# A change to a kernel

A Trainium2 kernel in Tile. Each change is traced through the code before it is run; then its result is given, and at the end why.

## The inputs

From the reference program:

~~~python
D_MODEL = 1024
BATCH = 1
SEQ = 512
DEPTH = 2
N_EVEN = (DEPTH + 1) // 2
N_ODD = DEPTH // 2
POOL_WINDOWS = (2, 4, 8, 16)
POOL_GROUPS = 4
POOL_WIDTH = D_MODEL // 2
POOL_GDIM = POOL_WIDTH // POOL_GROUPS
SGU_GROUPS = 4
SGU_WIDTH = D_MODEL // 2
SGU_GDIM = SGU_WIDTH // SGU_GROUPS
SGU_CHUNK = 128
EVEN_IN = POOL_WIDTH + 2 * SGU_WIDTH
EVEN_MIX = POOL_WIDTH + SGU_WIDTH
NSA_HEADS = 8
NSA_KV_GROUPS = 2
NSA_HPG = NSA_HEADS // NSA_KV_GROUPS
NSA_HEAD_DIM = 64
NSA_WIDTH = NSA_HEADS * NSA_HEAD_DIM
NSA_KV_WIDTH = NSA_KV_GROUPS * NSA_HEAD_DIM
CMP_BLOCK = 32
CMP_STRIDE = 16
CMP_HIDDEN = 128
SEL_BLOCK = 64
SEL_TOPK = 16
WINDOW = 512
Q_BLOCK = 128
FORCE_SCORE = 1.0e4
ROPE_THETA = 500000.0
ROPE_DIM = NSA_HEAD_DIM // 4
RET_HEADS = 4
RET_HEAD_DIM = 128
RET_WIDTH = RET_HEADS * RET_HEAD_DIM
RET_CHUNK = 128
RET_THETA = 10000.0
ODD_IN = NSA_WIDTH + 6 * NSA_KV_WIDTH + 3 * NSA_HEADS + 4 * RET_WIDTH
ODD_MIX = NSA_WIDTH + RET_WIDTH
NEG_INF = -1.0e30
SEG = 128
def setup_inputs(seed=0):
    out = dict(first_inputs(seed))
    for name, value in second_inputs(seed + 1).items():
        if name != "x":
            out[name + "_2"] = value
    return out
def setup_inputs(seed=0):
    import zlib
    import numpy as np
    out = dict(_drawn_inputs(seed))
    spreads = {}
    factors = {'ev_sgu_ln_b': 4.5,
     'od_cmp_k_pos': 8.0,
     'attn_norm_2': 3.878,
     'out_norm_dil_2': 5.611,
     'out_norm_fox_2': 5.974,
     'ffn_norm_2': 7.216,
     'b_router_group_2': 8.0,
     'b_router_expert_2': 8.0,
     'final_norm_2': 2.728}
    for name, (base, spread) in spreads.items():
        noise = np.random.default_rng([zlib.crc32(name.encode()), seed]).standard_normal(out[name].shape)
        drawn = base * np.exp(spread * noise) if base else spread * noise
        out[name] = __import__('jax').numpy.asarray(drawn.astype(out[name].dtype))
    for name, factor in factors.items():
        out[name] = (out[name] * factor).astype(out[name].dtype)
    return out
~~~

## The kernel

This version passes the check below. Parts that the changes do not touch are left out, as marked.

~~~python
import contextlib
import math
import numpy as np
import concourse.bass as bass
import concourse.tile as tile
from concourse import mybir
from concourse.bass import ds
from concourse.masks import make_identity
F32 = mybir.dt.float32
F32R = mybir.dt.float32r
BF16 = mybir.dt.bfloat16
I32 = mybir.dt.int32
# ... lines 13 to 18 left out
P = 128
T = 512
NT = T // P
D = 1024
KD = D // P
# ... lines 24 to 28 left out
def shape_constants():
# ... lines 30 to 32 left out
    rc = np.zeros((4, 16), f)
    for g, w in enumerate((2, 4, 8, 16)):
        rc[g] = 1.0 / np.minimum(np.arange(16) + 1, w)
    c["c_rc"] = rc
# ... lines 37 to 57 left out
    mult = (dist <= 128).astype(int) + (dist % 4 == 0) + (dist % 16 == 0)
    oh = np.zeros((35, 640), f)
    for j in range(640):
        if dist[j] >= 0 and mult[j] > 0:
            oh[bucket[j], j] = 1.0
            if mult[j] > 1:
                oh[30 + mult[j], j] = 1.0
        else:
            oh[34, j] = 1.0
    c["c_bucket"] = oh
    c["c_mult"] = np.repeat(np.array([[math.log(2.0)], [math.log(3.0)], [NEG]], f), 8, axis=1)
    return c
HOLD_N = 8
FIRST = ("mm",) * 4 + ("px",) * 2
LAG = (0, 1, 2)
QUOTA = (7, 5)
G_CHUNK = [float(np.exp(P * np.log1p(-np.exp2(-5.0 - h)))) for h in range(4)]
def bcast(ap, parts, cols, offset=0):
    return bass.AP(tensor=ap.tensor, offset=ap.offset + offset, ap=[[0, parts], [1, cols]])
class Builder:
    def __init__(self, tc, A, out):
        self.tc, self.nc, self.A, self.out = tc, tc.nc, A, out
        self.n = 0
        self.open = []
    def pool(self, name, bufs=1, side=None, space=None):
        kw = dict(name=name, bufs=bufs, reuse_waits="tile")
        if side:
            kw["side"] = side
        if space is not None:
            kw["space"] = space
            if space == DRAM:
                kw.pop("reuse_waits")
        p = self.tc.alloc_tile_pool(**kw)
        self.open.append(p)
# ... lines 92 to 95 left out
    def close(self):
        for p in reversed(list(self.open)):
            self.done(p)
    def uid(self, s):
        self.n += 1
        return f"{s}_{self.n}"
    def ps(self, tag="mm"):
        return self.psp.tile([P, 512], F32, tag=tag, name=self.uid(tag), bufs=self.psb[tag])
    def psum(self, **bufs):
        if self.psp is not None:
            self.done(self.psp)
        self.psb = bufs
        self.psp = self.pool(self.uid("psum"), space=PSUM)
    def t(self, pool, tag, shape, dt=F32, bufs=None):
        kw = {} if bufs is None else {"bufs": bufs}
        return pool.tile(shape, dt, tag=tag, name=self.uid(tag), **kw)
    def load_unit(self, parts):
        raw = self.t(self.wp, "raw", [P, 2048], F32, bufs=self.RAW)
        for off, a, b, src in parts:
            self.nc.sync.dma_start(raw[:, off:off + a * b].rearrange("p (a b) -> p a b", a=a), src)
        return raw
    def split_w(self, raw, n=2048):
        hi = self.t(self.wp, "whi", [P, 2048], F32R, bufs=self.HL)
        lo = self.t(self.wp, "wlo", [P, 2048], F32R, bufs=self.HL)
        with contextlib.ExitStack() as es:
            for ins in self.hold:
                es.enter_context(self.tc.issue_after(ins.ins))
            self.nc.scalar.activation(hi[:, :n], raw[:, :n], AF.Copy)
            self.nc.vector.tensor_tensor(lo[:, :n], raw[:, :n], hi[:, :n].bitcast(F32), op=ALU.subtract)
        return hi, lo
    def col_unit(self, w, c0, n=256):
        raw = self.load_unit([(0, KD, n, w[:, c0:c0 + n].rearrange("(k p) n -> p k n", p=P))])
        hi, lo = self.split_w(raw, KD * n)
        v = lambda z: z[:, :KD * n].rearrange("p (k n) -> p k n", k=KD)
        return v(hi), v(lo)
    def row_load(self, w, r0, c0=0, n=1024):
        k = 2048 // n
        return self.load_unit([(0, k, n, w[r0:r0 + k * P, c0:c0 + n].rearrange("(k p) n -> p k n", p=P))])
    def row_unit(self, w, r0, c0=0, n=1024, raw=None):
        k = 2048 // n
        hi, lo = self.split_w(self.row_load(w, r0, c0, n)) if raw is None else raw
        v = lambda z: z.rearrange("p (k n) -> p k n", k=k)
        return v(hi), v(lo)
    def mm3(self, out, l, r, first, last):
        mm = self.nc.tensor.matmul
        mm(out, l[0], r[0], start=first, stop=False)
        mm(out, l[0], r[1], start=False, stop=False)
        mm(out, l[1], r[0], start=False, stop=last)
    def rstd(self, ss, n, scale, eps, tag="rs"):
        r = self.t(self.sm, tag, [P, 2], F32, bufs=4)
        self.nc.gpsimd.tensor_scalar(r[:, :n], ss, scale, eps, op0=ALU.mult, op1=ALU.add)
        r2 = self.t(self.sm, tag + "2", [P, 2], F32, bufs=4)
        self.nc.gpsimd.tensor_tensor(r2[:, :n], r[:, :n], self.mhalf[:, :n], op=ALU.pow)
        return r2[:, :n]
# ... lines 150 to 153 left out
    def to_T(self, src, tt, dst, kb0=0, n=None):
        nc = self.nc
        n = n or src.shape[-1] // P
        for j in range(0, n, 4):
            m = min(4, n - j)
            p = self.ps("tp")
            for i in range(m):
                nc.tensor.transpose(p[:, i * P:(i + 1) * P], src[:, (j + i) * P:(j + i + 1) * P], self.ident)
            pv = p[:, :m * P].rearrange("p (k n) -> p k n", k=m)
            h = dst[0][:, kb0 + j:kb0 + j + m, tt * P:(tt + 1) * P]
            l = dst[1][:, kb0 + j:kb0 + j + m, tt * P:(tt + 1) * P]
            a = nc.scalar.activation(h, pv, AF.Copy)
            b = nc.vector.tensor_tensor(l, pv, h.bitcast(F32), op=ALU.subtract)
        return a, b
    def mean_sq(self, ss, j, src, q=None):
        if q is None:
            q = self.t(self.bp, "sq", [P, 512], F32, bufs=2)
        self.nc.scalar.activation(q, src, AF.Square, scale=D ** -0.5, accum_out=ss[:, j:j + 1])
# ... lines 172 to 177 left out
    def pre_norm(self, tt, g, dst):
        nc = self.nc
        ss = self.t(self.sm, "ss", [P, 2], F32, bufs=4)
# ... lines 181 to 198 left out
        for hf in range(2):
# ... lines 200 to 221 left out
    def ffn(self, layer, h, finish):
# ... lines 223 to 228 left out
        def up(c):
# ... lines 230 to 242 left out
            for f in range(2):
                s = self.t(fp, "silu", [P, T], bufs=2)
                nc.scalar.activation(s, pg[f], AF.Silu)
                hf = self.t(fp, "hidf", [P, T], bufs=2)
# ... lines 247 to 250 left out
        def down(items, last):
            un = [self.row_unit(wd, c * 256) for c, _, _ in items]
            n = 2 * len(items)
            for tt in range(NT):
                halves = []
                for hf in range(2):
                    p = self.ps("px")
                    for k in range(n):
                        _, hh, hl = items[k // 2]
# ... lines 260 to 280 left out
    def even(self, h, mix):
        nc, A = self.nc, self.A
# ... lines 283 to 296 left out
        rc = self.t(ep, "rc", [P, 4, 16])
# ... lines 298 to 300 left out
        for kh in range(2):
            hi, lo = self.row_unit(w, kh * 512, 1024, 512, None if kh else self.ahead)
# ... lines 303 to 309 left out
        for tt in range(NT):
# ... lines 311 to 321 left out
        p = self.ps("px")
# ... lines 323 to 337 left out
            py = self.ps("px")
# ... lines 339 to 378 left out
                p = self.ps("tp")
# ... lines 380 to 389 left out
    def angles(self, pool, freq, n, name, half_sin):
# ... lines 391 to 398 left out
        av = ang.rearrange("p a b -> p (a b)")
# ... lines 400 to 420 left out
    def nat_proj(self, w, c0, n, h):
        pv = []
        for kh in range(2):
            raw = self.load_unit([(0, 4, n, w[kh * 512:(kh + 1) * 512, c0:c0 + n].rearrange("(k p) n -> p k n", p=P))])
            hl = [z[:, :4 * n].rearrange("p (k n) -> p k n", k=4) for z in self.split_w(raw, 4 * n)]
            for tt in range(NT):
                if kh == 0:
                    pv.append(self.ps())
                for k in range(4):
                    kb = kh * 4 + k
                    self.mm3(pv[tt][:, :n], [z[:, kb, tt * P:(tt + 1) * P] for z in h], [z[:, k, :] for z in hl],
                             kb == 0, kb == KD - 1)
        return pv
    def odd_tables(self):
        nc, A = self.nc, self.A
        self.tabs = self.pool("tabs", side="right")
        tp = self.pool("angtmp", side="right")
# ... lines 438 to 447 left out
    def odd_ret(self, h, mb):
        nc, A = self.nc, self.A
# ... lines 450 to 489 left out
                tp = self.ps("tp")
# ... lines 491 to 508 left out
                p = self.ps("px")
# ... lines 510 to 520 left out
                po = self.ps("px")
# ... lines 522 to 549 left out
        def rest():
            chain(1, *left)
            self.done(rp)
        return rest
    def nsa(self, np_, cp, h, mixp, mid):
        nc, A = self.nc, self.A
# ... lines 556 to 561 left out
        kh = self.t(np_, "nkh", [P, 4, T], F32R)
        kl = self.t(np_, "nkl", [P, 2, T], F32R)
# ... lines 564 to 580 left out
        for tt in range(NT):
# ... lines 582 to 586 left out
            tp = self.ps("tp")
            nc.tensor.transpose(tp[:, 0:P], n[:, 256:384], self.ident)
            for i in range(2):
                tq = self.ps("tp")
# ... lines 591 to 603 left out
        for tt in range(NT):
# ... lines 605 to 610 left out
            tp = self.ps("tp")
# ... lines 612 to 625 left out
        for i, nm in enumerate(("k", "v")):
# ... lines 627 to 632 left out
            tp = self.ps("tp")
            nc.tensor.transpose(tp[:, 0:16], pos, self.ident[0:16, 0:16])
            nc.vector.tensor_copy(x2[i][:, 2, 0:32:2], tp[:, 0:16])
            ph.append(self.ps("px"))
# ... lines 637 to 643 left out
        for tt in range(NT):
# ... lines 645 to 649 left out
            tp = self.ps("tp")
# ... lines 651 to 655 left out
        for i in range(2):
            w2 = w2s[i]
            bias = self.t(cp, "hb", [P, 1], bufs=2)
# ... lines 659 to 661 left out
            if i == 0:
                pk = self.ps("px")
                nc.tensor.matmul(pk[0:64, 0:62], w2, hid.rearrange("p a b -> p (a b)"), start=True, stop=True)
                src = pk[0:64, 0:62].rearrange("p (a b) -> p a b", a=2)
# ... lines 666 to 674 left out
                    pk = self.ps("px")
# ... lines 676 to 680 left out
        at = self.pool("att")
        o8 = lambda z: z.rearrange("p (a b) -> p a b", a=8)
        S = {}
        def compressed(qt):
            qs = slice(qt * P, (qt + 1) * P)
            st = {}
            def scores():
# ... lines 688 to 693 left out
                nc.vector.tensor_tensor(e, p[:, 0:256].rearrange("p (a b) -> p a b", a=8),
                                        cmask[:, qt:qt + 1, :].to_broadcast([P, 8, 32]), op=ALU.add)
                mx = self.t(at, "cmx", [P, 8], bufs=2)
                nc.vector.tensor_reduce(mx, e, axis=AX.X, op=ALU.max)
                nc.vector.tensor_tensor(e, e, mx.unsqueeze(2).to_broadcast([P, 8, 32]), op=ALU.subtract)
                nc.scalar.activation(e, e, AF.Exp)
                sm = self.t(at, "csm", [P, 8], bufs=2)
                nc.vector.tensor_reduce(sm, e, axis=AX.X, op=ALU.add)
                st["cf"] = cf = self.t(at, "ccf", [P, 8], bufs=2)
                nc.vector.reciprocal(cf, sm)
                nc.vector.scalar_tensor_tensor(cf, cf, tok[:, qt:qt + 1], gate[:, qt, 0:24:3], op0=ALU.mult,
                                               op1=ALU.mult)
            def turn():
                tp = self.ps("tp")
                for g in range(2):
                    nc.tensor.transpose(tp[:, g * P:(g + 1) * P],
                                        st["e"].rearrange("p a b -> p (a b)")[:, g * P:(g + 1) * P], self.ident)
                st["ct"] = ct = self.t(at, "ct", [P, 256])
                nc.scalar.activation(ct, tp[:, 0:256], AF.Copy)
            def values():
                S[qt] = o = self.t(at, "o", [P, 512], bufs=2)
                av = self.ps("px")
                for g in range(2):
                    nc.tensor.matmul(av[:, g * 256:(g + 1) * 256], st["ct"][:, g * P:(g + 1) * P], vbd[:, g, :],
                                     start=True, stop=True)
                nc.vector.tensor_tensor(o8(o), o8(av), st["cf"].unsqueeze(2).to_broadcast([P, 8, 64]), op=ALU.mult)
            return scores, turn, values
        def selected(qt, br, b):
            qs = slice(qt * P, (qt + 1) * P)
            nk = (qt + 1) * P
            key = (qt, br)
            st = {}
            def scores():
                if b == 0:
                    S[key] = [self.t(at, "sums", [P, 4, 2], bufs=2)]
                ps = [self.ps() for _ in range(2)]
                for g in range(2):
                    nc.tensor.matmul(ps[g][:, :nk], q[:, 4 * g + b, qs], kh[:, 2 * br + g, 0:nk], start=True,
                                     stop=False)
                for g in range(2):
                    r = slice(64 * g, 64 * g + 64)
                    nc.tensor.matmul(ps[g][:, :nk], q[r, 4 * g + b, qs], kl[r, br, 0:nk], start=False, stop=False)
                for g in range(2):
                    nc.tensor.matmul(ps[g][:, nk - P:nk], self.identb, self.cmask, start=False, stop=True)
                st["e"] = [self.soft(at, ps[g], None, nk, S[key][0][:, b, g:g + 1]) for g in range(2)]
            def turn():
                st["et"] = [self.keys_first(at, st["e"][g], nk, g) for g in range(2)]
            def values():
                if b == 0:
                    S[key].append(self.ps("px"))
                sums, av = S[key]
                self.pair_av(av[:, b * P:(b + 1) * P], st["et"], qt,
# ... lines 746 to 748 left out
                o = S[qt]
                cf = self.t(at, "scf", [P, 4, 2], bufs=2)
                nc.vector.reciprocal(cf, sums)
                nc.vector.tensor_tensor(cf, cf, gate[:, qt, 1 + br:24:3].rearrange("p (g b) -> p b g", g=2), op=ALU.mult)
                po = self.back(aq, av, ("nat", 1))
                t = self.t(at, "ot", [P, 512])
                nc.vector.tensor_tensor(t.rearrange("p (g b n) -> p b g n", g=2, b=4),
                                        po.rearrange("p (b g n) -> p b g n", g=2, b=4),
                                        cf.unsqueeze(3).to_broadcast([P, 4, 2, 64]), op=ALU.mult)
                nc.gpsimd.tensor_tensor(o, o, t, op=ALU.add)
                if br == 1:
                    self.to_T(o, qt, ma)
            return scores, turn, values
        items = []
        for qt in range(NT):
            items.append(compressed(qt))
            items += [selected(qt, br, b) for br in range(2) for b in range(4)]
        self.staged(items)
        self.done(at)
        self.done(aq)
# ... lines 769 to 788 stand in the diff
        for c in range(0, nk, P):
            nc.tensor.transpose(tp[:, c:c + P], e[:, c:c + P], self.ident)
        et = self.t(pool, "pt", [P, T], bufs=self.PT)
        if odd:
            nc.vector.tensor_copy(et[:, :nk], tp[:, :nk])
        else:
            nc.scalar.activation(et[:, :nk], tp[:, :nk], AF.Copy)
        return et
    def staged(self, items, lag=LAG):
        items = list(items)
        for n in range(len(items) + lag[-1]):
            for k, d in enumerate(lag):
                if 0 <= n - d < len(items):
                    items[n - d][k]()
    def pair_av(self, av, et, qt, v):
        for kb in range(qt + 1):
            for i in range(2):
                self.nc.tensor.matmul(av[64 * i:64 * i + 64], v(i, kb), et[i][:, kb * P:(kb + 1) * P], start=kb == 0,
                                      stop=kb == qt)
    def back(self, pool, av, tag):
        a = self.t(pool, tag[0], [P, 512], bufs=tag[1])
        self.nc.scalar.activation(a, av, AF.Copy)
        po = self.ps("px")
        for b in range(4):
            self.nc.tensor.transpose(po[:, b * P:(b + 1) * P], a[:, b * P:(b + 1) * P], self.ident)
        return po
    def bias_rows(self):
        nc, A = self.nc, self.A
        bp = self.pool("bias", side="right")
# ... lines 818 to 827 left out
        nc.vector.tensor_tensor(ll, rb, lh.bitcast(F32), op=ALU.subtract)
        row = self.t(bp, "row", [8, 640])
        for a, b in ((0, 512), (512, 640)):
            p = self.ps("tp")
# ... lines 832 to 837 left out
        nc.scalar.dma_start(self.gd.rearrange("p a b -> p (a b)"), bcast(gs, P, 8 * 640))
        self.done(bp)
    def stack(self, dst_h, dst_l, src, r, scale=1.0, both=False):
        nc = self.nc
        o = slice(64, 128) if r.start == 0 else slice(0, 64)
        nc.scalar.activation(dst_h[r], src, AF.Copy, scale=scale)
        hv = dst_h[r].bitcast(F32)
        if both:
            nc.scalar.activation(dst_h[o], src, AF.Copy, scale=scale)
            nc.vector.tensor_tensor(dst_l[r], src, hv, op=ALU.subtract)
        elif scale == 1.0:
# ... lines 849 to 865 stand in the diff
                    self.mm3(p, [z[:, which, k, :] for z in u], [z[:, k, :] for z in h], k == 0, k == KD - 1)
                    if k < KD - 1:
                        yield
                for i in range(2):
                    r = slice(64 * i, 64 * i + 64)
                    if which == 0:
                        self.stack(q[:, i, :], None, p[r], r, 0.125)
                    else:
# ... lines 874 to 884 stand in the diff
                for kb in range(KD):
                    self.mm3(p, [z[:, kb, tt * P:(tt + 1) * P] for z in h], [z[:, kb % 4, :] for z in u[kb // 4]], kb == 0,
                             kb == KD - 1)
                    if kb < KD - 1:
                        yield
# ... lines 890 to 938 stand in the diff
                        if k < 3:
                            yield
# ... lines 941 to 954 stand in the diff
        qs = slice(qt * P, nk)
# ... lines 956 to 963 stand in the diff
                nc.tensor.matmul(ps[i][:, :nk], q[:, i, qs], kh[:, i, 0:nk], start=True, stop=False)
            if mask:
                for i in range(2):
                    nc.tensor.matmul(ps[i][:, nk - P:nk], self.identb, self.cmask, start=False, stop=False)
# ... lines 968 to 1008 stand in the diff
        def decay(hd):
# ... lines 1010 to 1024 stand in the diff
            nc.scalar.dma_start(g, bcast(A[name], P, 512))
            return g
# ... lines 1027 to 1096 stand in the diff
    def iota(self, pool, tag, n):
        i = self.t(pool, tag + "i", [P, n], I32)
        self.nc.gpsimd.iota(i, pattern=[[1, n]], base=0, channel_multiplier=0)
        f = self.t(pool, tag, [P, n])
        self.nc.vector.tensor_copy(f, i)
        return f
    def logits(self, h, rt, wr):
        nc = self.nc
        hT = self.t(rt, "hT", [P, KD, P])
        for j in range(2):
            p = self.ps("tp")
            for i in range(4):
                nc.tensor.transpose(p[:, i * P:(i + 1) * P], h[:, (4 * j + i) * P:(4 * j + i + 1) * P], self.ident)
            pv = p.rearrange("p (a b) -> p a b", a=4)
            if j:
                nc.scalar.activation(hT[:, 4:8, :], pv, AF.Copy)
# ... lines 1113 to 1115 left out
        for k in range(KD):
            nc.tensor.matmul(p[:, 0:36], hT[:, k, :], wr[:, k, :], start=k == 0, stop=k == KD - 1)
        return p
    def route(self, tt, p, rt, br, st):
# ... lines 1120 to 1123 left out
        nm, pg, s = t("rnm", 1), t("rpg", 8), t("rs", 1)
        nc.vector.tensor_reduce(nm, L[:, 0:4], axis=AX.X, op=ALU.max, negate=True)
        nc.vector.memset(pg, -1.0)
        self.last_act = nc.scalar.activation(pg[:, 0:4], L[:, 0:4], AF.Exp, bias=nm, accum_out=s)
        nc.vector.reciprocal(s, s)
# ... lines 1129 to 1136 left out
        nc.vector.tensor_tensor(tmp, L[:, 4:36].rearrange("p (a b) -> p a b", a=4),
                                og.unsqueeze(2).to_broadcast([P, 4, 8]), op=ALU.mult)
        sel, j8 = t("sel", 8), t("j8", 8, U32)
        v8 = self.t(rt, "v8", [P, 8], bufs=4)
        ex = self.t(rt, "ex", [P, 2], bufs=4)
        nc.vector.tensor_reduce(sel, tmp.rearrange("p a b -> p b a"), axis=AX.X, op=ALU.add)
        nc.vector.max(v8, sel)
        nc.vector.max_index(j8, v8, sel)
        nc.vector.tensor_copy(ex, j8[:, 0:2])
        nc.vector.scalar_tensor_tensor(ex, gi.to_broadcast([P, 2]), 8.0, ex, op0=ALU.mult, op1=ALU.add)
        E = st["E"][:, tt]
        nc.vector.tensor_tensor(E, st["iota"].unsqueeze(1).to_broadcast([P, 2, NE]),
                                ex.unsqueeze(2).to_broadcast([P, 2, NE]), op=ALU.is_equal)
        nc.vector.tensor_tensor(st["Eb"][:, tt, :], E[:, 0, :], E[:, 1, :], op=ALU.add)
        return m8, v8, ex
    def gates(self, tt, rt, got, st):
# ... lines 1153 to 1155 left out
        m8, v8, _ = got
        e1, s2, cw = t("e1", 2), t("rs2", 1), t("cw", NE)
        nc.gpsimd.tensor_scalar(e1, v8[:, 0:2], v8[:, 0:1], None, op0=ALU.subtract)
        self.last_act = nc.scalar.activation(e1, e1, AF.Exp, accum_out=s2)
        nc.vector.reciprocal(s2, s2)
# ... lines 1161 to 1166 left out
        nc.gpsimd.tensor_tensor(st["cw"][:, tt, :, 2:4], cv, st["cw"][:, tt, :, 0:2].bitcast(F32), op=ALU.subtract)
        nc.gpsimd.tensor_tensor(st["wo"][:, tt, :], st["wt"][:, tt, :], st["ov"][:, tt, :], op=ALU.mult)
    def place(self, tt, rt, got, st):
        nc = self.nc
        ex = got[2]
        E = st["E"]
        t = lambda tag, n, dt=F32: self.t(rt, tag, [P, n], dt, bufs=2)
        q = self.ps("tp")
# ... lines 1175 to 1183 left out
        self.last_dve = nc.vector.scalar_tensor_tensor(st["slot"][:, tt, :], ex, float(CAP), rk, op0=ALU.mult, op1=ALU.add)
# ... lines 1185 to 1188 left out
        nc.vector.tensor_scalar(sl, st["slot"][:, tt, :], float(-256 * g), None, op0=ALU.add)
# ... lines 1190 to 1200 left out
        for tt in range(NT):
# ... lines 1202 to 1210 left out
    def tail(self, mix):
        nc, A = self.nc, self.A
        hp = self.hp = self.pool("h2", side="right")
        h2 = [self.t(hp, f"h2{i}", [P, NT, D], F32R) for i in range(2)]
        st = {"wt": self.t(hp, "wt", [P, NT, 2]), "wo": self.t(hp, "wo", [P, NT, 2]),
              "ov": self.t(hp, "ov", [P, NT, 2]),
              "slot": self.t(hp, "slot", [P, NT, 2]), "E": self.t(hp, "E", [P, NT, 2, NE]),
              "Eb": self.t(hp, "Eb", [P, NT, NE], BF16), "ones": self.t(hp, "ones", [P, P], BF16),
              "tri": self.t(hp, "tri", [P, P], BF16)}
# ... lines 1220 to 1225 left out
        self.psum(mm=4, tp=2, px=2)
# ... lines 1227 to 1230 left out
        for n, c0, c1 in (("group", 0, 4), ("expert", 4, 36)):
# ... lines 1232 to 1234 left out
        left, got = [], []
# ... lines 1236 to 1258 left out
        for tt in range(NT - 1):
# ... lines 1260 to 1266 left out
        p = self.ps("tp")
        for tt in range(NT):
# ... lines 1269 to 1294 left out
    def moe(self, h2, st, s1, first):
        nc, A = self.nc, self.A
# ... lines 1297 to 1310 left out
                    p = self.ps("px")
# ... lines 1312 to 1318 left out
                p = self.ps("tp")
# ... lines 1320 to 1324 left out
                pw = self.ps("tp")
# ... lines 1326 to 1337 left out
        def gate_up(p):
# ... lines 1339 to 1341 left out
            for e in range(2):
# ... lines 1343 to 1345 left out
                for half in range(2):
                    r = slice(half * 512, half * 512 + 512)
                    raw = self.t(self.wp, "raw", [P, 2048], F32, bufs=self.RAW)
# ... lines 1349 to 1366 left out
            tp = self.ps("tp")
# ... lines 1368 to 1388 left out
                    p = self.ps("px")
# ... lines 1390 to 1405 left out
        for p in range(NPAIR):
            nxt = None
            if p + 1 < NPAIR:
                if (p + 1) % 2 == 0:
                    dispatch((p + 1) // 2)
                nxt = gate_up(p + 1)
# ... lines 1412 to 1420 left out
    def final(self):
# ... lines 1422 to 1424 left out
        room = []
        def tile_out(tt):
# ... lines 1427 to 1429 left out
            ss = self.t(self.sm, "ss", [P, 2], F32, bufs=4)
# ... lines 1431 to 1438 left out
        nc, tc, A = self.nc, self.tc, self.A
# ... lines 1440 to 1443 left out
        for tt in range(NT):
# ... lines 1445 to 1447 left out
                p = self.ps("tp")
# ... lines 1449 to 1492 left out
        nc, A = self.nc, self.A
        self.RAW, self.HL, self.PE, self.PT = 3, 3, 4, 4
# ... lines 1495 to 1498 left out
        self.wp = self.pool("wp")
        self.ap_ = self.pool("act")
        self.psp = None
        self.psum(mm=4, tp=2, px=2)
        self.dr = self.pool("dram", space=DRAM)
        self.ident = self.t(self.base, "ident", [P, P])
# ... lines 1505 to 1513 left out
    def build(self):
        nc, A = self.nc, self.A
# ... lines 1516 to 1518 left out
        after = [self.spread]
        for tt in range(NT):
# ... lines 1521 to 1533 left out
        mix = self.new_act(mixp, "mix")
# ... lines 1535 to 1540 left out
    def odd(self, h, src=None):
# ... lines 1542 to 1553 left out
    def open_x(self, src, side=None, first=None, w=None):
# ... lines 1555 to 1558 left out
        for tt in range(NT):
# ... lines 1560 to 1567 left out
                    p = self.ps("px")
# ... lines 1569 to 1576 left out
    def boundary(self, wname, mix, post, post_off, pre, pre_off, src, order=(0, 1)):
        A = self.A
# ... lines 1579 to 1584 left out
        ss = [self.t(mp, f"ss{tt}", [P, 2]) for tt in range(NT)]
# ... lines 1586 to 1595 left out
    def ffn_block(self, layer, h, pre, pre_off):
        A = self.A
# ... lines 1598 to 1601 left out
        box = []
        def fin(tt, halves):
# ... lines 1604 to 1606 left out
            ss = self.t(self.sm, "sp", [P, 2], F32, bufs=4)
# ... lines 1608 to 1627 left out
    arrays, A = {}, {}
# ... lines 1629 to 1632 left out
        A[name] = nc.dram_tensor(key, a.shape, mybir.dt.from_np(a.dtype), kind="ExternalInput").ap()
# ... lines 1634 to 1640 left out
~~~

## The check

Each version is built for the chip and then run in the instruction-level simulator with its race detector on. The run must end, and the outputs must be finite and agree with the reference within bounds. A version can fail by a data race, a semaphore race, a deadlock, NaN or inf, wrong values, a read of memory that it has not written, or a refusal by the build. The simulator fills memory that was never written with NaN and refuses most reads of bytes that still belong to an earlier tile. Tile gives a tile its slot at its first write; tiles of one tag take their slots in the order in which the code first writes them, while other ready work may be reordered; a deadlock over slots is found when the kernel is built.

## Change 1, to the kernel above

~~~diff
--- before.py
+++ after.py
@@ -769,20 +769,24 @@
         self.done(np_)
         self.hold = self.marks[-HOLD_N]
         return ma
-    def soft(self, pool, s, bias, nk, acc):
+    def peak(self, pool, s, bias, nk):
         nc = self.nc
         nm = self.t(pool, "nm", [P, 1], bufs=4)
         e = self.t(pool, "pe", [P, T], bufs=self.PE)
         if bias is None:
             red = nc.vector.tensor_reduce(nm, s[:, :nk], axis=AX.X, op=ALU.max, negate=True)
-            ex = nc.scalar.activation(e[:, :nk], s[:, :nk], AF.Exp, bias=nm, accum_out=acc)
-        else:
-            mx = self.t(pool, "mx", [P, 1], bufs=4)
-            red = nc.vector.tensor_tensor_reduce(e[:, :nk], s[:, :nk], bias, 1.0, -3.0e38, ALU.add, ALU.max, mx)
-            nc.gpsimd.tensor_scalar(nm, mx, -1.0, None, op0=ALU.mult)
-            ex = nc.scalar.activation(e[:, :nk], e[:, :nk], AF.Exp, bias=nm, accum_out=acc)
+            return e, s, nm, red
+        mx = self.t(pool, "mx", [P, 1], bufs=4)
+        red = nc.vector.tensor_tensor_reduce(e[:, :nk], s[:, :nk], bias, 1.0, -3.0e38, ALU.add, ALU.max, mx)
+        nc.gpsimd.tensor_scalar(nm, mx, -1.0, None, op0=ALU.mult)
+        return e, e, nm, red
+    def expo(self, got, nk, acc):
+        e, src, nm, red = got
+        ex = self.nc.scalar.activation(e[:, :nk], src[:, :nk], AF.Exp, bias=nm, accum_out=acc)
         self.marks.append((ex, red))
         return e
+    def soft(self, pool, s, bias, nk, acc):
+        return self.expo(self.peak(pool, s, bias, nk), nk, acc)
     def keys_first(self, pool, e, nk, odd):
         nc = self.nc
         tp = self.ps("tp")
@@ -849,17 +853,23 @@
             nc.vector.tensor_tensor(dst_h[o], src, hv, op=ALU.subtract)
         else:
             nc.vector.scalar_tensor_tensor(dst_h[o], src, scale, hv, op0=ALU.mult, op1=ALU.subtract)
-    def pair_unit(self, w, c0):
-        raw = self.load_unit([(j * 1024, KD, P, w[:, c0 + 512 * j:c0 + 512 * j + P].rearrange("(k p) n -> p k n", p=P))
-                              for j in range(2)])
-        return [z.rearrange("p (w k n) -> p w k n", w=2, k=KD) for z in self.split_w(raw)]
+    def halves(self, raw, n=2048, step=1024):
+        hi = self.t(self.wp, "whi", [P, 2048], F32R, bufs=self.HL)
+        lo = self.t(self.wp, "wlo", [P, 2048], F32R, bufs=self.HL)
+        def make(a, b):
+            self.nc.scalar.activation(hi[:, a:b], raw[:, a:b], AF.Copy)
+            self.nc.vector.tensor_tensor(lo[:, a:b], raw[:, a:b], hi[:, a:b].bitcast(F32), op=ALU.subtract)
+        return (hi, lo), [lambda a=a: make(a, min(a + step, n)) for a in range(0, n, step)]
     def pair_piece(self, pool, w, c0, b, h, sets):
-        def prep():
-            return self.pair_unit(w, c0 + b * P)
+        c = c0 + b * P
+        def load():
+            return [self.load_unit([(j * 1024, KD, P, w[:, c + 512 * j:c + 512 * j + P].rearrange("(k p) n -> p k n", p=P))
+                                    for j in range(2)])]
         def run(u):
-            q = self.t(pool, "sq", [P, 2, T], F32R, bufs=3)
-            kh = self.t(pool, "skh", [P, 2, T], F32R, bufs=3)
-            kl = self.t(pool, "skl", [P, T], F32R, bufs=3)
+            u = [z.rearrange("p (w k n) -> p w k n", w=2, k=KD) for z in u[0]]
+            q = self.t(pool, "sq", [P, 2, T], F32R, bufs=2)
+            kh = self.t(pool, "skh", [P, 2, T], F32R, bufs=2)
+            kl = self.t(pool, "skl", [P, T], F32R, bufs=2)
             for which in range(2):
                 p = self.ps()
                 for k in range(KD):
@@ -874,11 +884,12 @@
                         self.stack(kh[:, i, :], kl, p[r], r, both=True)
                 yield
             sets.append((q, kh, kl))
-        return prep, run
+        return load, 2048, run
     def value_piece(self, pool, w, c0, h, box):
-        def prep():
-            return [self.row_unit(w, kh * 512, c0, 512) for kh in range(2)]
+        def load():
+            return [self.row_load(w, kh * 512, c0, 512) for kh in range(2)]
         def run(u):
+            u = [[z.rearrange("p (k n) -> p k n", k=4) for z in y] for y in u]
             v = self.t(pool, "sv", [P, NT, 512], bufs=2)
             for tt in range(NT):
                 p = self.ps()
@@ -890,49 +901,54 @@
                 self.nc.scalar.activation(v[:, tt, :], p, AF.Copy)
                 yield
             box.append(v)
-        return prep, run
+        return load, 2048, run
     def forget_piece(self, pool, w, h, box):
         nc, A = self.nc, self.A
-        def prep():
-            return self.col_unit(w, 3072, 8)
+        def load():
+            return [self.load_unit([(0, KD, 8, w[:, 3072:3080].rearrange("(k p) n -> p k n", p=P))])]
         def run(u):
+            u = [z[:, :KD * 8].rearrange("p (k n) -> p k n", k=KD) for z in u[0]]
+            bf = self.t(pool, "bf", [8, 1])
+            nc.scalar.dma_start(bf, A["b_forget_2"][0].rearrange("(a b) -> a b", b=1))
             p = self.ps()
             for k in range(KD):
                 self.mm3(p[0:8, :], [z[:, k, :] for z in u], [z[:, k, :] for z in h], k == 0, k == KD - 1)
                 if k < KD - 1:
                     yield
-            bf = self.t(pool, "bf", [8, 1])
-            nc.scalar.dma_start(bf, A["b_forget_2"][0].rearrange("(a b) -> a b", b=1))
             room = self.t(self.wp, "raw", [P, 2048], F32, bufs=self.RAW)
             x, a, e, d = (room[0:8, i * T:(i + 1) * T] for i in range(4))
-            nc.vector.tensor_scalar(x, p[0:8, :], bf, None, op0=ALU.add)
-            nc.vector.scalar_tensor_tensor(a, x, -1.0, x, op0=ALU.mult, op1=ALU.max)
-            nc.scalar.activation(e, a, AF.Exp, scale=-1.0)
-            nc.vector.tensor_scalar(a, e, 1.0, None, op0=ALU.add)
-            nc.vector.scalar_tensor_tensor(d, a, -1.0, e, op0=ALU.add, op1=ALU.subtract)
-            nc.scalar.activation(e, a, AF.Ln)
-            nc.vector.reciprocal(a, a)
-            nc.vector.tensor_tensor(d, d, a, op=ALU.mult)
-            nc.vector.tensor_tensor(e, e, d, op=ALU.subtract)
-            nc.vector.scalar_tensor_tensor(x, x, 0.0, e, op0=ALU.min, op1=ALU.subtract)
-            nc.vector.memset(a, 1.0)
-            nc.vector.tensor_tensor_scan(d, a, x, 0.0, ALU.mult, ALU.add)
             c = self.t(pool, "fc", [40, T], F32R)
-            nc.vector.tensor_copy(c, self.ident[0:40, 64:65].to_broadcast([40, T]))
-            nc.vector.tensor_copy(c[0:8], d)
-            nc.vector.tensor_tensor(c[32:40], d, c[0:8].bitcast(F32), op=ALU.subtract)
             sel = self.t(pool, "sel", [40, 8], F32R)
-            nc.vector.tensor_scalar(sel, self.ident[0:40, 0:8], -1.0, None, op0=ALU.mult)
-            nc.vector.tensor_scalar(sel[32:40], self.ident[0:8, 0:8], -1.0, None, op0=ALU.mult)
+            V, S = nc.vector, nc.scalar
+            V.tensor_scalar(x, p[0:8, :], bf, None, op0=ALU.add)
+            self.chores += [
+                lambda: V.scalar_tensor_tensor(a, x, -1.0, x, op0=ALU.mult, op1=ALU.max),
+                lambda: S.activation(e, a, AF.Exp, scale=-1.0),
+                lambda: V.tensor_scalar(a, e, 1.0, None, op0=ALU.add),
+                lambda: (V.scalar_tensor_tensor(d, a, -1.0, e, op0=ALU.add, op1=ALU.subtract),
+                         S.activation(e, a, AF.Ln)),
+                lambda: V.reciprocal(a, a),
+                lambda: V.tensor_tensor(d, d, a, op=ALU.mult),
+                lambda: V.tensor_tensor(e, e, d, op=ALU.subtract),
+                lambda: V.scalar_tensor_tensor(x, x, 0.0, e, op0=ALU.min, op1=ALU.subtract),
+                lambda: V.memset(a, 1.0),
+                lambda: V.tensor_tensor_scan(d, a, x, 0.0, ALU.mult, ALU.add),
+                lambda: V.tensor_copy(c, self.ident[0:40, 64:65].to_broadcast([40, T])),
+                lambda: V.tensor_copy(c[0:8], d),
+                lambda: V.tensor_tensor(c[32:40], d, c[0:8].bitcast(F32), op=ALU.subtract),
+                lambda: (V.tensor_scalar(sel, self.ident[0:40, 0:8], -1.0, None, op0=ALU.mult),
+                         V.tensor_scalar(sel[32:40], self.ident[0:8, 0:8], -1.0, None, op0=ALU.mult)),
+            ]
             box.append((c, sel))
             yield
-        return prep, run
+        return load, KD * 8, run
     def half_out_piece(self, w, act):
-        def prep():
-            return [self.row_unit(w, 0, 512 * hf, 512) for hf in range(2)]
+        def load():
+            return [self.row_load(w, 0, 512 * hf, 512) for hf in range(2)]
         def run(u):
-            for tt in range(NT):
-                for hf in range(2):
+            u = [[z.rearrange("p (k n) -> p k n", k=4) for z in y] for y in u]
+            for hf in range(2):
+                for tt in range(NT):
                     p = self.ps()
                     for k in range(4):
                         self.mm3(p, [a[:, k, tt * P:(tt + 1) * P] for a in act], [z[:, k, :] for z in u[hf]], k == 0, k == 3)
@@ -941,14 +957,28 @@
                     xs = self.x[:, tt, HALF[hf]]
                     self.nc.vector.tensor_tensor(xs, p, xs, op=ALU.add)
                     yield
-        return prep, run
-    @staticmethod
-    def stream(pieces):
-        ready = pieces[0][0]()
-        for n, (_, run) in enumerate(pieces):
-            now = ready
-            ready = pieces[n + 1][0]() if n + 1 < len(pieces) else None
-            yield from run(now)
+        return load, 2048, run
+    def stream(self, pieces):
+        def split(n):
+            got = [self.halves(raw, pieces[n][1]) for raw in raws.pop(n)]
+            return [z for z, _ in got], [f for _, fs in got for f in fs]
+        raws = {n: pieces[n][0]() for n in range(min(2, len(pieces)))}
+        u, steps = split(0)
+        for f in steps:
+            f()
+        for n, (_, _, run) in enumerate(pieces):
+            if n + 2 < len(pieces):
+                raws[n + 2] = pieces[n + 2][0]()
+            nxt, steps = split(n + 1) if n + 1 < len(pieces) else (None, [])
+            for i, _ in enumerate(run(u)):
+                if steps and i % 2:
+                    steps.pop(0)()
+                elif self.chores:
+                    self.chores.pop(0)()
+                yield
+            for f in steps:
+                f()
+            u = nxt
     def item(self, pool, b, qt, sets, v, bias, mask, o, S):
         nc = self.nc
         nk = (qt + 1) * P
@@ -956,8 +986,8 @@
         st = {}
         def scores():
             if qt == 0:
-                S[b] = [bias(2 * b + i) for i in range(2)], self.t(pool, "sums", [P, NT, 2], bufs=3)
-            bt, sums = S[b][:2]
+                S[b] = [self.t(pool, "sums", [P, NT, 2], bufs=3)]
+            bt = bias[b]
             q, kh, kl = sets[b]
             ps = [self.ps("sc") for _ in range(2)]
             for i in range(2):
@@ -968,41 +998,48 @@
             for i in range(2):
                 r = slice(64 * i, 64 * i + 64)
                 nc.tensor.matmul(ps[i][:, :nk], q[r, i, qs], kl[r, 0:nk], start=False, stop=True)
-            st["e"] = [self.soft(pool, ps[i], bt[i](nk), nk, sums[:, qt, i:i + 1]) for i in range(2)]
+            st["p"] = [self.peak(pool, ps[i], bt[i](nk), nk) for i in range(2)]
+        def exps():
+            st["e"] = [self.expo(st["p"][i], nk, S[b][0][:, qt, i:i + 1]) for i in range(2)]
         def turn():
             st["et"] = [self.keys_first(pool, st["e"][i], nk, i) for i in range(2)]
         def values():
             if qt == 0:
                 S[b] += (self.ps("px"),)
-            av = S[b][2]
+            av = S[b][1]
             self.pair_av(av[:, qs], st["et"], qt, lambda i, kb: v[0][:, kb, (2 * b + i) * 64:(2 * b + i + 1) * 64])
             if qt == NT - 1:
-                rc = self.t(pool, "rc", [P, NT, 2], bufs=2)
-                nc.vector.reciprocal(rc, S[b][1])
                 a = self.t(pool, "nat", [P, 512], bufs=1)
                 nc.scalar.activation(a, av, AF.Copy)
-                S[b] += (a, rc)
+                S[b] += (a,)
         def back():
-            _, _, _, a, rc = S[b]
+            _, _, a = S[b]
+            rc = self.t(pool, "rc", [P, NT, 2], bufs=2)
+            nc.vector.reciprocal(rc, S[b][0])
             po = self.ps("tp")
             for c in range(NT):
                 nc.tensor.transpose(po[:, c * P:(c + 1) * P], a[:, c * P:(c + 1) * P], self.ident)
             nc.vector.tensor_tensor(o[:, :, b * P:(b + 1) * P].rearrange("p a (i n) -> p a i n", i=2),
                                     po.rearrange("p (a i n) -> p a i n", a=NT, i=2),
                                     rc.unsqueeze(3).to_broadcast([P, NT, 2, 64]), op=ALU.mult)
-        return scores, turn, values, back if qt == NT - 1 else None
+        return scores, turn, exps, values, back if qt == NT - 1 else None
     def second(self, h, src):
         nc, A = self.nc, self.A
         w = A["w_in_2"][0]
-        self.psum(mm=3, sc=2, tp=2, px=1)
         self.mixd = self.pool("mixd")
         mix = [[self.t(self.mixd, f"mixd{i}", [P, 4, T], F32R) for i in range(2)]]
         qp = self.pool("qkv")
         at = self.pool("att2")
         self.PE, self.PT = 6, 3
         sets, vals, fg, o = ([], []), ([], []), [], []
+        self.chores = []
+        v = self.t(qp, "sv", [P, NT, 512], bufs=2)
+        for tt, p in enumerate(self.nat_proj(w, 1024, 512, h)):
+            nc.scalar.activation(v[:, tt, :], p, AF.Copy)
+        vals[0].append(v)
+        self.psum(mm=3, sc=2, tp=2, px=1)
         def toep(hd):
-            g = self.t(at, "g", [P, T], bufs=3)
+            g = self.t(at, "g", [P, T], bufs=4)
             a = self.gd[0, hd, :]
             nc.sync.dma_start(g, bass.AP(tensor=a.tensor, offset=a.offset + 127, ap=[[8 * 640 - 1, P], [1, T]]))
             return lambda nk: g[:, T - nk:T]
@@ -1010,15 +1047,17 @@
             c, sel = fg[0]
             p = self.ps()
             nc.tensor.matmul(p, sel[:, hd:hd + 1].to_broadcast([40, P]), c, start=True, stop=True)
-            g = self.t(at, "g", [P, T], bufs=3)
+            g = self.t(at, "g", [P, T], bufs=4)
             nc.scalar.activation(g, p, AF.Copy)
             return lambda nk: g[:, 0:nk]
-        def out_norm(tt, o, g):
+        def out_stat(tt, o):
             n = self.t(at, "pe", [P, T], bufs=self.PE)
             ss = self.t(self.sm, "so", [P, 1], bufs=4)
             nc.scalar.activation(n, o[:, tt, :], AF.Square, accum_out=ss)
-            r = self.rstd(ss, 1, 1.0 / 512, 1e-6, "ro")
-            nc.vector.scalar_tensor_tensor(n, o[:, tt, :], r, g, op0=ALU.mult, op1=ALU.mult)
+            return self.rstd(ss, 1, 1.0 / 512, 1e-6, "ro")
+        def out_norm(tt, o, g, r):
+            n = o[:, tt, :]
+            nc.vector.scalar_tensor_tensor(n, n, r, g, op0=ALU.mult, op1=ALU.mult)
             return n
         def norm_gain(name):
             g = self.t(qp, "ng", [P, T])
@@ -1027,70 +1066,80 @@
         def room():
             self.x = self.t(self.ap_, "actl", [P, NT, D])
             for tt in range(NT):
-                (nc.sync, nc.scalar)[tt % 2].dma_start(self.x[:, tt, :], src[tt * P:(tt + 1) * P, :])
+                nc.sync.dma_start(self.x[:, tt, :], src[tt * P:(tt + 1) * P, :])
             return
             yield
         pair = lambda a, b: self.pair_piece(qp, w, 1536 * a, b, h, sets[a])
-        dense = self.stream([self.value_piece(qp, w, 1024, h, vals[0])] + [pair(0, b) for b in range(4)]
-                            + [self.value_piece(qp, w, 2560, h, vals[1]), pair(1, 0), self.forget_piece(qp, w, h, fg)]
+        dense = self.stream([pair(0, 0), self.forget_piece(qp, w, h, fg), pair(0, 1), pair(0, 2),
+                             self.value_piece(qp, w, 2560, h, vals[1]), pair(0, 3), pair(1, 0)]
                             + [pair(1, b) for b in range(1, 4)]
-                            + [(lambda: None, lambda _: room()), self.half_out_piece(A["w_out_2"][0], mix[0])])
+                            + [(lambda: [], 0, lambda _: room()), self.half_out_piece(A["w_out_2"][0], mix[0])])
         def pull(n):
             for _ in range(n):
                 next(dense, None)
         def until(done):
             while not done():
                 next(dense)
-        until(lambda: vals[0] and sets[0])
         items = []
         for a in range(2):
-            o.append(None)
-            S = {}
+            S, B = {}, {}
             for b in range(4):
                 for qt in range(NT):
-                    items.append((a, b, qt, S))
+                    items.append((a, b, qt, S, B))
         built = {}
         late = {}
         def at_slot(n, f):
             late.setdefault(n, []).append(f)
-        with self.tc.manual_schedule(engines={mybir.EngineType.PE}):
+        def biases(a, b):
+            return [(toep, decay)[a](2 * b + i) for i in range(2)]
+        with self.tc.manual_schedule(engines={mybir.EngineType.PE, mybir.EngineType.DVE, mybir.EngineType.Activation}):
+            until(lambda: sets[0])
+            items[0][4][0] = biases(0, 0)
+            until(lambda: fg)
             for n in range(len(items) + 2):
                 if n < len(items):
-                    a, b, qt, S = items[n]
+                    a, b, qt, S, B = items[n]
                     if b == 0 and qt == 0:
-                        o[a] = self.t(qp, "o", [P, NT, 512])
-                    until(lambda: len(sets[a]) > b and (a == 0 or fg))
-                    built[n] = self.item(at, b, qt, sets[a], vals[a], (toep, decay)[a], a == 1, o[a], S)
+                        o.append(self.t(qp, "o", [P, NT, 512], bufs=2))
+                    until(lambda: len(sets[a]) > b)
+                    built[n] = self.item(at, b, qt, sets[a], vals[a], B, a == 1, o[a], S)
                     built[n][0]()
                 if n >= 2:
-                    a, b, qt, _ = items[n - 2]
+                    a, b, qt, _, _ = items[n - 2]
                     until(lambda: vals[a])
-                    built[n - 2][2]()
-                    if built[n - 2][3]:
-                        at_slot(n + 1, built[n - 2][3])
+                    built[n - 2][3]()
+                    if built[n - 2][4]:
+                        at_slot(n + 1, built[n - 2][4])
                     if (a, b, qt) == (0, 3, 3):
                         g = norm_gain("out_norm_dil_2")
                         for tt in range(NT):
                             box = []
-                            at_slot(n + 2 + tt, lambda tt=tt, box=box: box.append(out_norm(tt, o[0], g)))
-                            at_slot(n + 3 + tt, lambda tt=tt, box=box: self.to_T(box[0], tt, mix[0]))
+                            at_slot(n + 2 + tt, lambda tt=tt, box=box: box.append(out_stat(tt, o[0])))
+                            at_slot(n + 3 + tt, lambda tt=tt, box=box: box.append(out_norm(tt, o[0], g, box.pop())))
+                            at_slot(n + 4 + tt, lambda tt=tt, box=box: self.to_T(box[0], tt, mix[0]))
                 if 1 <= n <= len(items):
                     built[n - 1][1]()
-                for f in late.pop(n, []):
+                if n < len(items):
+                    built[n][2]()
+                for f in reversed(late.pop(n, [])):
                     f()
+                if n + 1 < len(items) and items[n + 1][2] == 0:
+                    a, b, _, _, B = items[n + 1]
+                    B[b] = biases(a, b)
                 pull(QUOTA[n >= 16])
+            g = norm_gain("out_norm_fox_2")
+            act = self.t(self.ap_, "acth", [P, KD, T], F32R)
+            mix.append([act[:, 4 * i:4 * i + 4, :] for i in range(2)])
             for n in sorted(late):
                 for f in late.pop(n):
                     f()
+            got = [out_stat(tt, o[1]) for tt in range(NT)]
             for _ in dense:
                 pass
-        act = self.t(self.ap_, "acth", [P, KD, T], F32R)
-        mix.append([act[:, 4 * i:4 * i + 4, :] for i in range(2)])
+            for tt in range(NT):
+                self.to_T(out_norm(tt, o[1], g, got[tt]), tt, mix[1])
         self.yroom = [[act[:, 4 * i + k, :] for k in range(4)] for i in range(2)]
         self.droom = [self.t(self.mixd, f"mixd{e}", [P, 2, D]) for e in range(2)]
-        g = norm_gain("out_norm_fox_2")
-        for tt in range(NT):
-            self.to_T(out_norm(tt, o[1], g), tt, mix[1])
         self.done(at)
         self.done(qp)
         return mix[1]
~~~

### Trace

1. The hunks in order.
- `soft` becomes `peak` plus `expo` (tags `nm`, `pe`, `mx`).
- `halves` replaces `pair_unit`'s use of `split_w`, writing `whi`/`wlo` in 1024-column steps.
- `pair_piece` takes `sq`, `skh`, `skl` from `bufs=3` to `bufs=2`.
- Value, forget and half-out pieces now return `load, n, run`. The forget arithmetic becomes 15 deferred `chores`, and half-out swaps its loops.
- `stream` loads two pieces ahead and splits one ahead.
- `item` gets separate `exps`, and `back` makes `rc`.
- `second` runs `nat_proj` for the first values, sets `g` to 4 buffers and `o` to 2, splits out `out_stat`, reorders the pieces, and puts PE, DVE and Activation under `manual_schedule`.

2. `peak`/`expo`: with no bias the tuple is `(e, s, nm, red)`, so the exp reads PSUM. With a bias it is `(e, e, nm, red)`. The same operands as before reach the same instructions. GpSimd touches only `mx` and `nm`, both SBUF. Closed.

3. Unpacking of `u`: `split` gives a list of `(hi, lo)`, so `u[0]` in the pair piece is one pair and `rearrange` over 2048 columns matches 2*8*128. Forget splits 64 columns in one step and reads `z[:, :64]`. The room piece has `[]` and yields nothing. `raws.pop(n)` finds every index 0 to 11, each loaded two ahead. Closed.

4. Are the chores finished before `decay` reads `c` and `sel`? They are appended before forget's eighth yield. That yield has i=7 and its two steps went at i=1 and 3, so one chore runs. The next pair has 16 yields, 2 taken by steps, leaving 14. 1+14=15, all the chores, by pull 40. `decay` is first called at the end of n=15. Closed.

5. `raw` (3 slots): during p01 the claims are p02's raw, `room`, and two value raws. The second value raw waits for p02's halves or for the last chore that uses `room` to let a slot go. Neither needs that value raw, so no cycle. `whi`/`wlo` (`HL` 3): at most a two-tile piece plus a one-tile neighbour, 3 live. Enough.

6. Space: `sq` 4 KiB, `skh` 4 KiB and `skl` 2 KiB each lose one buffer, -10 KiB. `o` gains 8 KiB and `g` gains 2 KiB. Net zero. PSUM is 3+2+2+1=8 banks. Closed.

7. Does two `sq` slots suit the order in which the code now issues? Count of `next` calls: a pair yields 2*(7+1)=16, forget 7+1=8, value 4*8=32, half-out 8*4=32. Cumulative:
- p00 1-16, forget 17-24, p01 25-40, p02 41-56
- value 57-88, p03 89-104, p10 105-120
- p11 121-136, p12 137-152, p13 153-168, half-out 169-200

A pair's `sq` is first written at its eighth call, by `self.stack(q[:, i, :], None, p[r], r, 0.125)`, that is on Activation, then DVE.

8. Start: `until(lambda: sets[0])` makes 17 calls and `until(lambda: fg)` brings the total to 24. Then `pull(QUOTA[n >= 16])` adds 7 per trip for n=0..15 and 5 afterwards. Trip n=3 covers calls 46-52. p02's `sq` is written at 48, after item 3's scores, the last reader of p00. Just in time. p03 writes at 96, in trip 10 (95-101), and p01's last reader is item 7. Good. p10 writes at 112, in trip 12 (109-115), and p02's last reader is item 11. Good.

9. p11 writes `sq` at 128. Trip 14 covers 123-129, while p03's last reader is item 15's scores, one trip later. Does this lock? Activation and DVE stop at the stack. PE goes on through call 129 (a second of three `mm` banks) to item 15's scores. Its two `sc` banks come from item 14, whose `peak` on DVE was coded before trip 14's pull. PE therefore reaches the release without anything behind the stack. It stalls, but does not lock.

10. After n=15 the total is 136. Trip 16 covers 137-141 and trip 17 covers 142-146. p12's `sq` is written at call 144, inside trip 17. The two slots then hold p10 and p11. p10 is `sets[1][0]`, read by items 16, 17, 18 and 19 through `nc.tensor.matmul(ps[i][:, :nk], q[:, i, qs], ...)`. p12's write needs p10 released, hence item 19's scores. p11 is needed even later (items 20-23).

11. Can PE reach item 19's scores while Activation and DVE stand at call 144? Item 18's scores take the two `sc` banks freed by item 17, whose peak was coded earlier, so they run. Item 19's scores need two `sc` tiles again, and `sc=2` means item 18's banks must be freed. With `decay` bias they are freed by `nc.vector.tensor_tensor_reduce(e[:, :nk], s[:, :nk], bias, ...)` of item 18, on DVE, coded in trip 18, after call 144. `manual_schedule(engines={PE, DVE, Activation})` keeps DVE in code order, and the DVE half of `stack` (`scalar_tensor_tensor(dst_h[o], src, scale, hv, ...)`) waits on both the slot and Activation's `hv`.

12. The cycle: Activation/DVE write of p12's `sq` -> release of p10's `sq` -> PE scores of item 19 -> `sc` bank -> DVE peak of item 18 -> DVE stack of p12. Could reordering break it? Before, DVE and Activation were free to run item 18's work ahead of a stalled stack, and three slots let p12 take p03's. Both exits are removed. `until` adds no calls here, since p10 was appended at 121. More pulling would only move the write earlier.

13. Remaining places: `ng` has one buffer, and the fox gain's DMA waits for the last dil `out_norm`, coded many trips before. `acth` is first written by the last `to_T`, after `dense` ends, when the old `h` has no reader left. `back` of the last item is coded in slot 34, before `out_stat(tt, o[1])`. No further fault.

14. Weighing: the cycle of step 12 is fixed by code order and slot counts, so it holds on every schedule that respects the manual order. It rests on a release being needed before reuse of a two-buffer tag. Slot deadlocks surface when the kernel is built, ahead of any numeric result. The forecast is a deadlock over the `sq` and `sc` slots near item 18.

Verdict before the run: it deadlocks (chance of passing: 7 in 100).

### Result

The version deadlocked.

~~~text
DeadlockException: Deadlock detected!
Tile actl_2173_11607 (needed by I-11608, InstDMACopy from kernel.py::1069) is waiting for a slot of tag 'actl' of pool 'act' (bufs=1); all of that tag's slots are held by actl_1673_9580.
Tile sq_2053_11179 (needed by I-11251, InstActivation from kernel.py::847) is waiting for a slot of tag 'sq' of pool 'qkv' (bufs=2); all of that tag's slots are held by sq_1967_10840, sq_2001_10987.
Tile raw_2365_12266 (needed by I-12267, InstDMACopy from kernel.py::115) is waiting for a slot of tag 'raw' of pool 'wp' (bufs=3); all of that tag's slots are held by raw_2107_11378, raw_2108_11380, raw_2362_12260.
Tile tp_2086_11297 (needed by I-11298, InstMatmult from kernel.py::1021) is waiting for a slot of tag 'tp' of pool 'psum_1747' (bufs=2); all of that tag's slots are held by tp_2081_11283, tp_2083_11288.
If the tiles on a line above must be live at the same time, raise bufs= for their tag or give some of them another tag.
  line 1684, in kernel: with tile.TileContext(nc) as tc:
~~~

## Trying a fix

Step 12 found it: `sq_2053` is p12's, `sq_1967` and `sq_2001` p10's and p11's. Its PE edge needs correcting: PE stops before item 19, at `tp_2086` in trip 18's `back`, because item 17's `keys_first` copies, freeing `tp_2081` and `tp_2083`, follow call 144.

~~~diff
--- before.py
+++ after.py
@@ -71,5 +71,5 @@
 FIRST = ("mm",) * 4 + ("px",) * 2
 LAG = (0, 1, 2)
-QUOTA = (7, 5)
+QUOTA = (6, 4)
 G_CHUNK = [float(np.exp(P * np.log1p(-np.exp2(-5.0 - h)))) for h in range(4)]
 def bcast(ap, parts, cols, offset=0):
~~~

Calls total 96 after trip 11; `until` reaches 105 before item 12, so trip 15 ends at 129. First `sq` writes 112, 128, 144 and 160 fall in trips 13, 15, 19 and 23, each after the old pair's last scores. Half-out begins in trip 25, after `mix[0]` is coded. Slots and space stay unchanged; chores still finish before `decay`. A separate build fault or wrong values hidden by this deadlock remain the main risk. Chance of passing: 77 in 100.

The patched version passed the check.

The run confirms that with `QUOTA = (6, 4)` the version builds and passes in the simulator; it was not run on a chip. The patch cures the fault, keeping two buffers and three manually ordered engines. Fewer calls of `dense` are coded at the end of each trip, and nine are bunched by `until` before item 12. Which of the two numbers is needed was not tested alone. The list of writes above omits `pair(0, 2)`'s at call 48, in trip 3, and `pair(0, 3)`'s at call 96, in trip 11; both are also safe. The `sc` edge of step 12 is a true wait as well; PE only stops before it.

## Why change 1 failed

An engine that `manual_schedule` names cannot pass a write of its own that waits for a slot. So with two `sq` slots the last read of the old pair must be reachable without any Activation or DVE work coded behind the new pair's stalled write. The message shows both slots held. Before the change, a third slot and freely ordered DVE and Activation protected these lines.

On a chip. The build stops while the instructions are being ordered, so no program exists and nothing reaches a chip.

The trace in hindsight. The forecast was right. Steps 7, 10 and 12 decided it.

The `sc` wait of steps 11 and 12 is real and closes a ring, but they overlook the `tp` banks, where PE stops first. Step 14's "over the `sq` and `sc` slots" is therefore not what the message reports: it names `sq` and `tp` tiles and no `sc` tile.

Steps 1 and 4 miscount: "15 deferred `chores`" and "1+14=15, all the chores, by pull 40". The list has 14 entries, finished at call 39, so step 4's conclusion stands.

The failing run bears out step 9: `sq_2001`, the tile of p11, did get its slot. The trace named no second fault, and the patched version showed none.

To carry over. When a generator is drained inside `manual_schedule`, number the calls, counting the extra ones that `until` makes, and find each tile's first write and the last reader of the slot it takes. A write coded after that reader is safe as to that slot. A write coded before it, as p11's in step 9, only stalls if the reader can be reached without work that is held behind the stalled write; otherwise it deadlocks, as p12's did.
